# A change to a kernel

A Trainium2 kernel in Tile. Each change is traced through the code before it is run; then its result is given, and at the end why.

## The inputs

From the reference program:

~~~python
D_MODEL = 1024
BATCH = 1
SEQ = 512
DEPTH = 1
RET_HEADS = 4
RET_DK = 64
RET_DV = 128
RET_QK = RET_HEADS * RET_DK
RET_V = RET_HEADS * RET_DV
CHUNK = 128
FOX_HEADS = 8
FOX_DH = 64
FOX_W = FOX_HEADS * FOX_DH
Q_BLOCK = 128
D_FF = -(-8 * D_MODEL // (3 * 256)) * 256
ROPE_BASE = 10000.0
EPS = 1e-6
IN_SIZES = (RET_QK, RET_QK, RET_V, RET_V, FOX_W, FOX_W, FOX_W, FOX_HEADS, D_MODEL, D_MODEL)
IN_COLS = sum(IN_SIZES)
kernel_name = "hybrid_retention_fox_gated_block"
_drawn_inputs = setup_inputs
def setup_inputs(seed: int = 0) -> dict:
    key = jax.random.key(seed)
    ks = jax.random.split(key, 16)
    f32 = jnp.float32
    nrm = lambda k, shp: jax.random.normal(k, shp, f32)
    L = DEPTH
    return {
        "x": nrm(ks[0], (BATCH, SEQ, D_MODEL)),
        "g_mix": 1.0 + 0.02 * nrm(ks[1], (L, D_MODEL)),
        "w_in": nrm(ks[2], (L, D_MODEL, IN_COLS)) * D_MODEL ** -0.5,
        "b_forget": 1.0 + 0.5 * nrm(ks[3], (L, FOX_HEADS)),
        "g_ret_norm": 1.0 + 0.02 * nrm(ks[4], (L, RET_V)),
        "w_ret_o": nrm(ks[5], (L, RET_V, D_MODEL)) * RET_V ** -0.5,
        "g_fox_q": 1.0 + 0.02 * nrm(ks[6], (L, FOX_DH)),
        "g_fox_k": 1.0 + 0.02 * nrm(ks[7], (L, FOX_DH)),
        "w_fox_o": nrm(ks[8], (L, FOX_W, D_MODEL)) * FOX_W ** -0.5,
        "w_out": nrm(ks[9], (L, D_MODEL, D_MODEL)) * D_MODEL ** -0.5,
        "g_ffn": 1.0 + 0.02 * nrm(ks[10], (L, D_MODEL)),
        "w_gate": nrm(ks[11], (L, D_MODEL, D_FF)) * D_MODEL ** -0.5,
        "w_up": nrm(ks[12], (L, D_MODEL, D_FF)) * D_MODEL ** -0.5,
        "w_down": nrm(ks[13], (L, D_FF, D_MODEL)) * D_FF ** -0.5,
    }
def setup_inputs(seed=0):
    import zlib
    import numpy as np
    out = dict(_drawn_inputs(seed))
    spreads = {}
    factors = {'g_mix': 3.226, 'g_ret_norm': 8.0, 'g_fox_q': 8.0, 'g_fox_k': 8.0, 'g_ffn': 11.645}
    for name, (base, spread) in spreads.items():
        noise = np.random.default_rng([zlib.crc32(name.encode()), seed]).standard_normal(out[name].shape)
        drawn = base * np.exp(spread * noise) if base else spread * noise
        out[name] = __import__('jax').numpy.asarray(drawn.astype(out[name].dtype))
    for name, factor in factors.items():
        out[name] = (out[name] * factor).astype(out[name].dtype)
    return out
~~~

## The kernel

This version passes the check below. Parts that the changes do not touch are left out, as marked.

~~~python
from contextlib import ExitStack
import numpy as np
import concourse.bass as bass
import concourse.tile as tile
from concourse import mybir
from concourse._compat import with_exitstack
F32 = mybir.dt.float32
F32R = mybir.dt.float32r
I32 = mybir.dt.int32
BF16 = mybir.dt.bfloat16
AF = mybir.ActivationFunctionType
ALU = mybir.AluOpType
AX = mybir.AxisListType
P = 128
D = 1024
S = 512
NT = S // P
NK = D // P
RH, RDK, RDV = 4, 64, 128
FH, FD = 8, 64
DFF = 2816
NF = DFF // P
EPS = 1e-6
MM3 = 3 / 2400.0
WARM = 8 * (512,) + 3 * (128,)
NEG = -1e30
PAD_CST, PAD_FTOK, PAD_SM = 104, 104, 32
C_GMIX = 0
C_GFFN = C_GMIX + NK
C_BF = C_GFFN + NK
C_GQ = C_BF + FH
C_GK = C_GQ + 1
C_ZETA = C_GK + 1
C_GCH = C_ZETA + RH
C_EARLY = C_GCH + 2
T_ID = 0
T_TRI = T_ID + P
T_MASK = T_TRI + P
C_TAB = T_MASK + P
C_COS = 0
C_SIN = C_COS + NT * 2 * 32
C_DEC = C_SIN + NT * 2 * 32
C_GRET = C_DEC + RH * P
C_XI = C_GRET + RH * RDV
C_LATE = C_XI + 2 * P
@with_exitstack
def block_kernel(ctx: ExitStack, tc, x, xT, c_early, c_tab, c_late, w_qf, w_tok, w_vg, w_a, w_y, w_o, w_gu, w_gl, w_dn, w_dh, out):
    nc = tc.nc
    PS = bass.MemoryType.PSUM
# ... lines 50 to 52 left out
    def after(ins, prev):
        tc.add_manual_dep(ins.ins, prev.ins.name, mybir.DependencyInfo(mybir.DependencyClass.NoSync, mybir.DependencyReason.DATA), reason="order")
    def in_order(ins):
        if pinned[0]:
            if pinned[1] is not None:
                after(ins, pinned[1])
            pinned[1] = ins
    def move(to, src):
        ins = nc.sync.dma_start(out=to, in_=src)
        if moves[0]:
            if moves[1] is not None:
                after(ins, moves[1])
            moves[1] = ins
        return ins
    moves = [False, None]
    def mm(o, **kw):
        in_order(nc.tensor.matmul(o, **kw))
    def turn(o, src):
        in_order(nc.tensor.transpose(out=o, in_=src, identity=ident))
    def f32(ap):
        return ap.bitcast(F32)
    cst = tc.alloc_tile_pool(name="cst", bufs=1, side="left")
    wp = tc.alloc_tile_pool(name="wp", bufs=1, side="left")
    ftok = tc.alloc_tile_pool(name="ftok", bufs=1, side="left")
    rtok = tc.alloc_tile_pool(name="rtok", bufs=1, side="left")
    drp = tc.alloc_tile_pool(name="drp", bufs=1, space=bass.MemoryType.DRAM)
    rwk = tc.alloc_tile_pool(name="rwk", bufs=2, side="left")
    sm = ctx.enter_context(tc.tile_pool(name="sm", bufs=2, side="right"))
    hp = tc.alloc_tile_pool(name="hp", bufs=1, side="right")
    bp = tc.alloc_tile_pool(name="bp", bufs=1, side="right")
    ps = tc.alloc_tile_pool(name="ps", bufs=2, space=PS)
    def bank(tag):
        return ps.tile([P, 512], F32, name=tag, tag=tag, bufs={"acc": 4, "sc": 2, "tp": 2}[tag])
    ce = cst.tile([P, C_EARLY], F32, name="ce")
    ss1 = cst.tile([P, NT], F32, name="ss1")
    rstd1 = cst.tile([P, NT], F32, name="rstd1")
    ones = cst.tile([P, P], F32, name="ones")
    gq = cst.tile([P, 1], F32, name="gq")
    r1 = cst.tile([P, S], F32, name="r1")
    cst.tile([P, PAD_CST], F32, name="pad")
    sm.tile([P, PAD_SM], F32, name="pad", tag="pad", bufs=1)
    warm = rwk.tile([P, 512], BF16, name="warm")
    nc.vector.memset(warm, 0.0)
    cold = sm.tile([P, 2], F32, name="cold", tag="cold", bufs=1)
    nc.gpsimd.memset(cold, 0.0)
    ctab = cst.tile([P, C_TAB], F32, name="ctab")
    ident, tri, mask = (ctab[:, o:o + P] for o in (T_ID, T_TRI, T_MASK))
    def rsqrt(dst, ss, inv_n, shape, nm, pool=None, behind=None):
        v = (pool or sm).tile(shape, F32, name=nm + "v", tag=nm + "v", bufs=1 if pool else 2)
        yi = (pool or sm).tile(shape, I32, name=nm + "y", tag=nm + "y", bufs=1 if pool else 2)
        a = (pool or sm).tile(shape, F32, name=nm + "a", tag=nm + "a", bufs=1 if pool else 2)
# ... lines 104 to 116 left out
    WU, WP = 1056, 1152
    RAW, WB, SG, PT, CBUF = 2, 3, 14, 2, 2
    RF, CF, PF, SF, LAG = (5.72, 4.64, 5.6, 4.6, 11.2), (3.0, 2.0, 2.26, 4.0), 5.9, (0.63, 0.83, 1.57, 1.4), 2
    VF, TAIL = 1.8, 2.2
    raw_pools, part_pools, turns = [wp] * RAW, [wp] * WB, [0, 0]
    def next_pool(pools, n):
        pool = pools[turns[n] % len(pools)]
        turns[n] += 1
        return pool, pools.count(pool)
    def load_w(src, width=1024):
        pool, bufs = next_pool(raw_pools, 0)
        raw = pool.tile([P, WU if pool is wp else 1024], F32, name="raw", tag="raw", bufs=bufs)
        load_w.last = move(raw[:, :width], src)
        return raw
    def split_raw(raw, width=1024):
        pool, bufs = next_pool(part_pools, 1)
        h = pool.tile([P, WP if pool is wp else 1024], F32R, name="wh", tag="wh", bufs=bufs)
        l = pool.tile([P, WP if pool is wp else 1024], F32R, name="wl", tag="wl", bufs=bufs)
        split_raw.last = (nc.scalar.copy(out=h[:, :width], in_=raw[:, :width]),
                          tt(out=l[:, :width], in0=raw[:, :width], in1=f32(h)[:, :width], op=ALU.subtract))
        return h, l
    def split_w(src, width=1024):
        h, l = split_raw(begun.pop(0) if begun else load_w(src, width), width)
        if coming:
            begun.append(load_w(*coming.pop(0)))
        return h, l
    begun, coming = [], []
    def gmix(k):
        return ce[:, C_GMIX + k:C_GMIX + k + 1]
    def gffn(k):
        return ce[:, C_GFFN + k:C_GFFN + k + 1]
    def three(o, sh, sl, mh, ml, first, last):
        mm(o, lhsT=sh, rhs=mh, start=first, stop=False)
        mm(o, lhsT=sh, rhs=ml, start=False, stop=False)
        mm(o, lhsT=sl, rhs=mh, start=False, stop=last)
    def split_ps(src, h, l):
        nc.scalar.copy(out=h, in_=src)
        tt(out=l, in0=src, in1=f32(h), op=ALU.subtract)
    xh = hp.tile([P, NK, S], F32R, name="xh")
    xl = hp.tile([P, NK, S], F32R, name="xl")
    xf = [rtok.tile([P, 4, S], F32, name="xf", tag=f"rtok{i}") for i in range(2)]
    xs = [ftok.tile([P, 2, D], F32, name="xs", tag=n) for n in ("qf", "kf")]
    raws = [wp.tile([P, WU], F32, name="raw", tag="raw", bufs=RAW) for u in range(2)]
    spare = ftok.tile([P, 2, 1024], F32, name="spare", tag="vf")
    raws += [spare[:, u, :] for u in range(2)]
    first_units = [[wp.tile([P, WP], F32R, name=n, tag=n, bufs=WB) for n in ("wh", "wl")] for u in range(4)]
    for k in range(NK):
# ... lines 164 to 170 left out
        if k == 2:
            for load in loads:
                tc.add_manual_dep(load.ins, head.ins.name, mybir.DependencyInfo(mybir.DependencyClass.Sync, mybir.DependencyReason.DATA), reason="the first two pairs of tiles come alone")
# ... lines 174 to 194 left out
    blocks = [bp.tile([P, 2, 1024], F32, name=f"blk{b}") for b in range(4)]
    def load_block(b):
        for v in range(2):
            nc.sync.dma_start(out=blocks[b][:, v, :], in_=w_vg[b, v])
# ... lines 199 to 208 left out
    cl = rtok.tile([P, C_LATE], F32, name="cl")
    nc.sync.dma_start(out=cl, in_=c_late)
    nc.gpsimd.memset(ones, 1.0)
    nc.gpsimd.tensor_scalar_mul(gq, ce[:, C_GQ:C_GQ + 1], FD ** -0.5)
    gk = ce[:, C_GK:C_GK + 1]
    def broadcast_cols(r, dst, wide=None, behind=None):
        pb = bank("tp")
        if wide is not None:
            one = nc.vector.tensor_copy(out=wide, in_=r.rearrange("p (t o) -> p t o", o=1).broadcast_to([P, NT, P]))
            if behind is not None:
                after(one, behind)
        for t in range(NT):
            if wide is None:
                rb = sm.tile([P, P], F32, name="rb", tag="rb")
                ts(out=rb, in0=ones, scalar1=r[:, t:t + 1], scalar2=None, op0=ALU.mult)
            turn(pb[:, t * P:(t + 1) * P], rb if wide is None else wide[:, t, :])
        nc.scalar.copy(out=dst, in_=pb)
    def tok_group(src, evac, cuts=(512,), done=(), behind=None):
        u = 0
        for c, w in enumerate(cuts):
            accs = [bank("acc") for _ in range(NT)]
            kpu = 1024 // (w // 256 * 256)
            for k in range(NK):
                if k % kpu == 0:
                    h, l = done[u] if u < len(done) else split_w(src(u, w * kpu), w * kpu)
                    if behind is not None and u == len(done):
                        after(split_raw.last[0], behind)
                    u += 1
# ... lines 237 to 243 left out
    def run(gen):
        for _ in gen:
            pass
    class Fill:
        def __init__(self, *gens):
            self.gens, self.debt = list(gens), 0.0
        def step(self):
            while self.gens:
                c = next(self.gens[0], None)
                if c is not None:
                    return c
                self.gens.pop(0)
            return None
        def __call__(self, us):
            self.debt += us
            while self.debt > 0:
                c = self.step()
                if c is None:
                    self.debt = 0.0
                else:
                    self.debt -= c
        def until(self, left):
            while len(self.gens) > left:
                self.step()
    def evac_to(dst, func):
        def f(t, c, acc):
            act(out=dst[:, t, :], in_=acc, func=func, scale=rstd1[:, t:t + 1])
        return f
    rz = rtok.tile([P, NT, 512], F32, name="rz", tag="rz")
    def unit(group):
        return lambda u, width: w_tok[group, u]
    B12, B11, B21, B22 = blocks
    xv = [f.rearrange("p (j o) t -> p j o t", o=2) for f in xf]
    HS = S // 2
    A11, A12, A21, A22 = ((0, 0), (1, 0), (0, HS), (1, HS))
    sums = ftok.tile([P, 2, 4, HS], F32, name="sums", tag="vf")
    def x_sum(n, p, q, op, behind=None):
        for i in range(2):
            to = sums[:, n, 2 * i:2 * i + 2, :]
            p_, q_ = (to if b is None else xv[i][:, :, b[0], b[1]:b[1] + HS] for b in (p, q))
            one = tt(out=to, in0=p_, in1=q_, op=op)
            if behind is not None:
                after(one, behind)
        h = bp.tile([P, 4, HS], F32R, name="sh", tag="sh", bufs=2)
        l = bp.tile([P, 4, HS], F32R, name="sl", tag="sl", bufs=2)
        split_to_parts(sums[:, n], h, l)
        return lambda j, tp: tuple(f[:, j, tp * P:(tp + 1) * P] for f in (h, l))
    def split_to_parts(src, h, l):
        nc.scalar.copy(out=h, in_=src)
        tt(out=l, in0=src, in1=f32(h), op=ALU.subtract)
    def x_block(b):
        return lambda j, tp: tuple(f[:, 2 * j + b[0], b[1] + tp * P:b[1] + (tp + 1) * P] for f in (xh, xl))
    def halves_of(block, add=None, behind=None):
        parts = []
        for v in range(2):
            if add is not None:
                one = tt(out=block[:, v, :], in0=block[:, v, :], in1=add[:, v, :], op=ALU.add)
                if behind is not None:
                    after(one, behind)
            parts.append(split_raw(block[:, v, :]))
        return parts
    def products(os, parts, stat, new, by_bank=False):
        steps = [(j, tp) for j in range(4) for tp in range(2)]
        for j, tp in sorted(steps, key=lambda s: s[1]) if by_bank else steps:
            h, l = parts[j // 2]
            cs = slice(j % 2 * 512, j % 2 * 512 + 512)
            sh, sl = stat(j, tp)
            for n, (a, b) in enumerate(((sh, h), (sl, h), (sh, l))):
                mm(os[tp], lhsT=a, rhs=b[:, cs], start=new and j + n == 0, stop=j == 3 and n == 2, skip_group_check=not new)
    def squares(t, behind):
        junk = ftok.tile([P, D], BF16, name="junk", tag="sq", bufs=1)
        one = act(out=junk, in_=xs[t // 2][:, t % 2, :], func=AF.Square, accum_out=ss1[:, t:t + 1])
        after(one, behind)
        return one
    def add_to(block, v, other, behind=None):
        one = tt(out=block[:, v, :], in0=block[:, v, :], in1=other[:, v, :], op=ALU.add)
        if behind is not None:
            after(one, behind)
# ... lines 322 to 325 left out
    s1 = x_sum(0, A21, A22, ALU.subtract)
    sq = squares(1, squares(0, split_raw.last[0]))
    b11_low = split_raw.last[1]
    add_to(B11, 0, B12)
    add_to(B11, 1, B12, b11_low)
    t1 = [split_raw(B11[:, 0, :])]
    after(split_raw.last[0], sq)
    sq = squares(3, squares(2, split_raw.last[0]))
    t1.append(split_raw(B11[:, 1, :]))
    after(split_raw.last[0], sq)
    t1_low = split_raw.last[1]
    us = [ftok.tile([P, 4, 512], F32, name="u", tag=n) for n in ("qf", "kf")]
# ... lines 338 to 342 left out
    def queue(ins):
        after(ins, turn_of[0])
        turn_of[0] = ins
        return ins
    def half(block, v):
        parts = split_raw(block[:, v, :])
        queue(split_raw.last[1])
        return parts
    def sum_half(block, v, other):
        queue(tt(out=block[:, v, :], in0=block[:, v, :], in1=other[:, v, :], op=ALU.add))
    def x_parts(n, p, q, op):
        for i in range(2):
            to = sums[:, n, 2 * i:2 * i + 2, :]
            p_, q_ = (to if b is None else xv[i][:, :, b[0], b[1]:b[1] + HS] for b in (p, q))
            queue(tt(out=to, in0=p_, in1=q_, op=op))
    def x_low(n):
        h = bp.tile([P, 4, HS], F32R, name="sh", tag="sh", bufs=2)
        l = bp.tile([P, 4, HS], F32R, name="sl", tag="sl", bufs=2)
        nc.scalar.copy(out=h, in_=sums[:, n])
        queue(tt(out=l, in0=sums[:, n], in1=f32(h), op=ALU.subtract))
        return lambda j, tp: tuple(f[:, j, tp * P:(tp + 1) * P] for f in (h, l))
# ... lines 364 to 370 left out
        after(nc.scalar.copy(out=us[tp][:, 3, :], in_=z_[tp]), b3_cast)
# ... lines 372 to 384 left out
    x_parts(0, None, A12, ALU.add)
    t3.append(half(B12, 1))
    products(x_, t3, s3, False)
    for tp in range(2):
        nc.scalar.copy(out=us[tp][:, 2, :], in_=x_[tp])
    b6 = [half(B22, 0)]
    s4 = x_low(0)
    b6.append(half(B22, 1))
    products(z_, b6, s4, False)
    wide = ftok.tile([P, NT, P], F32, name="wide", tag="sq", bufs=1)
    vr = rtok.tile([P, NT, 512], F32, name="vr", tag="rtok0")
    gs = rtok.tile([P, NT, 512], F32, name="gs", tag="rtok1")
# ... lines 397 to 405 left out
    def act_queue(ins):
        after(ins, turn_act[0])
        turn_act[0] = ins
    def scaled(o, bank_, t):
        act_queue(act(out=o, in_=bank_, func=AF.Copy, scale=rstd1[:, t:t + 1]))
    def gate_of(t):
        act_queue(act(out=gs[:, t, :], in_=gs[:, t, :], func=AF.Silu, scale=rstd1[:, t:t + 1]))
# ... lines 413 to 426 left out
    orp = tc.alloc_tile_pool(name="orp", bufs=1, side="right")
    sgp = tc.alloc_tile_pool(name="sgp", bufs=1, side="right")
    orh = orp.tile([P, RH, S], F32R, name="orh")
    orl = orp.tile([P, RH, S], F32R, name="orl")
# ... lines 431 to 437 left out
    fox = {}
    def ret_rotate(t):
        z5 = rz[:, t, :].rearrange("p (a h s d) -> p a h s d", a=2, h=RH, s=2)
        z1, z2 = z5[:, :, :, 0, :], z5[:, :, :, 1, :]
        c = cosv[:, t].broadcast_to([P, 2, RH, 32])
        s = sinv[:, t].broadcast_to([P, 2, RH, 32])
        rot = rwk.tile([P, 512], F32, name="rot", tag="rot")
        r5 = rot.rearrange("p (a h s d) -> p a h s d", a=2, h=RH, s=2)
        ta = rwk.tile([P, 2, RH, 32], F32, name="ta", tag="ta", bufs=1)
        tb = rwk.tile([P, 2, RH, 32], F32, name="tb", tag="tb", bufs=1)
        first = gp.tensor_tensor(out=ta, in0=z1, in1=c, op=ALU.mult)
        if t == 0:
            tc.add_manual_dep(first.ins, last_low.ins.name, mybir.DependencyInfo(mybir.DependencyClass.Sync, mybir.DependencyReason.DATA), reason="GpSimd's part comes behind most of the sums")
        gp.tensor_tensor(out=tb, in0=z2, in1=s, op=ALU.mult)
        gp.tensor_tensor(out=r5[:, :, :, 0, :], in0=ta, in1=tb, op=ALU.subtract)
        td = rwk.tile([P, 2, RH, 32], F32, name="td", tag="ta", bufs=1)
        tcc = rwk.tile([P, 2, RH, 32], F32, name="tcc", tag="tb", bufs=1)
# ... lines 455 to 457 left out
        kz = rwk.tile([P, 256], F32, name="kz", tag="kz")
        last = gp.tensor_tensor(out=kz.rearrange("p (h d) -> p h d", h=RH), in0=rot[:, 256:512].rearrange("p (h d) -> p h d", h=RH),
                         in1=ce[:, C_ZETA:C_ZETA + RH].rearrange("p (h o) -> p h o", o=1).broadcast_to([P, RH, RDK]), op=ALU.mult)
        ret[t].update(rot=rot, kz=kz, rotated=last)
    def ret_turn(t):
        rot = ret[t]["rot"]
        rT = rwk.tile([P, 6, P], F32, name="rT", tag="rT")
        pt = bank("tp")
        for j in range(4):
            turn(pt[:, j * P:(j + 1) * P], rot[:, j * P:(j + 1) * P])
        nc.scalar.copy(out=rT[:, 0:4, :], in_=pt.rearrange("p (j q) -> p j q", j=4))
        tt(out=rT[:, 4:6, :], in0=rT[:, 0:2, :], in1=xiT, op=ALU.mult)
        ret[t].update(rT=rT)
    def ret_scores(t):
        rT, kz = ret[t]["rT"], ret[t]["kz"]
        sT = rwk.tile([P, 512], F32, name="sT", tag="sT")
        sps = [bank("tp") for e in range(2)]
        for e, sp in enumerate(sps):
            rows = slice(e * 64, (e + 1) * 64)
            for a in range(2):
                mm(sp[:, a * P:(a + 1) * P], lhsT=rT[rows, 2 + a, :], rhs=rT[rows, a, :], start=True, stop=True)
            tt(out=sT[:, e * 256:(e + 1) * 256], in0=sp[:, 0:256], in1=dec[:, e * 256:(e + 1) * 256], op=ALU.mult)
        ret[t].update(sT=sT)
        if t < NT - 1:
            kv = (ret[t - 1]["o"][0] if t else bank("sc"))[:, 256:512]
            for h in range(RH):
                rows = slice((h % 2) * 64, (h % 2 + 1) * 64)
                mm(kv[rows, (h // 2) * P:(h // 2 + 1) * P], lhsT=kz[:, h * RDK:(h + 1) * RDK], rhs=vr[:, t, h * P:(h + 1) * P], start=True, stop=True)
            sn = rwk.tile([P, 2, P], F32, name="sn", tag="sn")
            if t == 0:
# ... lines 488 to 493 left out
    def ret_values(t):
        rT, sT = ret[t]["rT"], ret[t]["sT"]
        o = [bank("sc") for e in range(2)]
        pairs = [(e, a, slice(a * P, (a + 1) * P)) for e in range(2) for a in range(2)]
        for e, a, os in pairs:
            h = 2 * a + e
            mm(o[e][:, os], lhsT=sT[:, (2 * e + a) * P:(2 * e + a + 1) * P], rhs=vr[:, t, h * P:(h + 1) * P], start=t == 0 or a == 0, stop=t == 0, skip_group_check=t > 0)
        if t:
            for e, a, os in pairs:
                rows = slice(e * 64, (e + 1) * 64)
                mm(o[e][:, os], lhsT=rT[rows, 4 + a, :], rhs=ret[t]["st"][rows, a, :], start=False, stop=True, skip_group_check=True)
        ret[t].update(o=o)
    def ret_norm(t):
        o = ret[t]["o"]
        o = [o[h % 2][:, (h // 2) * P:(h // 2 + 1) * P] for h in range(RH)]
        mv = sm.tile([P, RH, 2], F32, name="mv", tag="mv")
        bs = sm.tile([P, RH, 6], F32, name="bs", tag="bs")
        r4 = sm.tile([P, RH], F32, name="r4", tag="r4")
# ... lines 512 to 517 left out
        og = rwk.tile([P, 512], F32, name="og", tag="og")
# ... lines 519 to 522 left out
    def ret_out(t):
        og = ret[t]["og"]
        after(gp.tensor_tensor(out=gs[:, t, :], in0=gs[:, t, :], in1=gret, op=ALU.mult), ret[1]["rotated"])
        tt(out=og, in0=og, in1=gs[:, t, :], op=ALU.mult)
        pt = bank("tp")
        for h in range(RH):
            turn(pt[:, h * P:(h + 1) * P], og[:, h * P:(h + 1) * P])
        tq = slice(t * P, (t + 1) * P)
        split_ps(pt.rearrange("p (h q) -> p h q", h=RH), orh[:, :, tq], orl[:, :, tq])
    vf = ftok.tile([P, NT, FH * FD], F32, name="vf", tag="vf")
    qf = ftok.tile([P, NT, FH * FD], F32, name="qf", tag="qf")
    kf = ftok.tile([P, NT, FH * FD], F32, name="kf", tag="kf")
    fz = ftok.tile([P, NT, FH], F32, name="fz")
    def head_norm(z):
        s8 = sm.tile([P, NT, FH], F32, name="s8", tag="s8")
        def one(t):
            sq = ftok.tile([P, 512], F32, name="sq", tag="sq", bufs=1)
            act(out=sq, in_=z[:, t, :], func=AF.Square)
            nc.vector.tensor_reduce(out=s8[:, t, :], in_=sq.rearrange("p (h d) -> p h d", h=FH), axis=AX.X, op=ALU.add)
            if t == NT - 1:
                r8 = sm.tile([P, NT, FH], F32, name="r8", tag="r8")
                rsqrt(r8.rearrange("p t h -> p (t h)"), s8.rearrange("p t h -> p (t h)"), 1.0 / FD, [P, NT * FH], "n8")
                for u in range(NT):
                    z3 = z[:, u, :].rearrange("p (h d) -> p h d", h=FH)
                    gp.tensor_tensor(out=z3, in0=z3, in1=r8[:, u, :].rearrange("p (h o) -> p h o", o=1).broadcast_to([P, FH, FD]), op=ALU.mult)
                normed.append(z)
        return one
    normed = []
    qnorm, knorm = head_norm(qf), head_norm(kf)
    def evac_qf(t, c, acc):
        sc = rstd1[:, t:t + 1]
        act(out=qf[:, t, c * 256:c * 256 + 256], in_=acc[:, 0:256], func=AF.Copy, scale=sc)
        if c:
            fox["fz"] = stt(out=fz[:, t, :], in0=acc[:, 256:264], scalar=sc, in1=ce[:, C_BF:C_BF + FH], op0=ALU.mult, op1=ALU.add)
            qnorm(t)
    def evac_kf(t, c, acc):
        act(out=kf[:, t, :], in_=acc, func=AF.Copy, scale=rstd1[:, t:t + 1])
        knorm(t)
    def fox_bias(h):
        cb = fwk.tile([P, S], F32, name="cb", tag="cb", bufs=CBUF)
        move(cb, cd[h:h + 1, :].broadcast_to([P, S]))
        return cb
    ra, rb = slice(0, FD), slice(FD, P)
    TRI, PSQ = (0, 3, 5, 6), 2
    def turn_heads(z, ts_=range(NT)):
        if 0 in ts_:
            turn_heads.sq = rtok.tile([P, 4, 4, NT, 32], F32, name="zsq", tag="rz")
        for t in ts_:
            nc.vector.transpose(out=turn_heads.sq.rearrange("p b a t j -> p a b t j")[:, :, :, t, :], in_=z[:, t, :].rearrange("p (a b j) -> p a b j", a=4, b=4))
    def put_heads(z, sq, name):
        zd = drp.tile([4, 32, 4, 512], F32, name="zd", tag="zd" + name)
        zt = z.rearrange("p t f -> p (t f)").rearrange("p (u c j) -> p u c j", c=4, j=32)
        for c in range(4):
            put = nc.sync.dma_start(out=zd[:, :, c, :].rearrange("b j x -> j b x"), in_=sq[32 * c:32 * c + 32].rearrange("p b a t j -> p b (a t j)"))
            after(put, load_w.last)
        for c in range(4):
            nc.sync.dma_start(out=zt[:, :, c, :], in_=zd[:, :, c, :].rearrange("b j (u i) -> (b j) u i", i=32))
    def turn_q():
        if normed and "rotated" in ret[NT - 1]:
            if "q" not in fox:
                turn_heads(qf)
            elif fox["q"] == 2:
                put_heads(qf, turn_heads.sq, "q")
            fox["q"] = fox.get("q", 0) + 1
    def fox_prep(a, e, part):
        r, o = ((ra, rb), (rb, ra))[e]
        z, g = ((kf, gk), (qf, gq))[part]
        zr, gr = z[r, a, :], g[r]
        h = fwk.tile([P, S], F32R, name=("tk", "tq")[part], tag=f"{('tk', 'tq')[part]}{e}", bufs=1)
        act(out=h[r], in_=zr, func=AF.Copy, scale=gr)
        to = h[o] if part else kls[e][r]
        stt(out=to, in0=zr, scalar=gr, in1=f32(h)[r], op0=ALU.mult, op1=ALU.subtract)
        fox[("k", "q")[part], e] = h
    def fox_twice(e):
        r, o = ((ra, rb), (rb, ra))[e]
        move(f32(fox["k", e])[o], f32(fox["k", e])[r])
    def fox_scores(a, e, i):
        tq, tk, kl = fox["q", e], fox["k", e], kls[e]
        if i == NT - 1:
            fox["cb"] = fox["bias"].pop(0)
            if e == 0:
                fox["rs", a] = sm.tile([P, 2, NT], F32, name="rs", tag="rs", bufs=2)
        cb = fox["cb"]
        n = (i + 1) * P
        m = max(n, 256)
        qs = slice(i * P, n)
        gp.tensor_tensor(out=cb[:, qs], in0=cb[:, qs], in1=mask, op=ALU.add)
        sc = bank(("sc", "tp")[i % 2])
        mm(sc[:, :m], lhsT=tq[:, qs], rhs=tk[:, :m], start=True, stop=False)
        mm(sc[:, :m], lhsT=tq[:, qs], rhs=kl[:, :m], start=False, stop=True)
        pr = fwk.tile([P, n], F32, name="pr", tag=f"pr{i}", bufs=1)
        nm = sm.tile([P, 1], F32, name="nm", tag="nm", bufs=4)
        nc.vector.tensor_tensor_reduce(out=pr[:, :n], in0=cb[:, :n], in1=sc[:, :n], scale=-1.0, scalar=3e38,
                                       op0=ALU.add, op1=ALU.min, accum_out=nm)
        fox["last"] = act(out=pr[:, :n], in_=pr[:, :n], func=AF.Exp, scale=-1.0, bias=nm, accum_out=fox["rs", a][:, e, i:i + 1])
        fox["pr", a, e, i] = pr
    def fox_turn(a, e, i):
        if i == NT - 1:
            fox["sq"] = fwk.tile([P, 4, 10, 32], F32, name="psq", tag="psq", bufs=PSQ)
        pr, to = fox["pr", a, e, i], fox["sq"].rearrange("p b c j -> p c b j")
        squares_ = pr.rearrange("p (k b j) -> p k b j", b=4, j=32)
        for k0, k1, step in ((0, min(i, 1), 3), (2, i, 1)):
            if k1 >= k0:
                c = TRI[k0] + i
                nc.vector.transpose(out=to[:, c:c + (k1 - k0) * step + 1:step], in_=squares_[:, k0:k1 + 1])
    def fox_put(a, e):
        pd = fox["pd"] = drp.tile([4, 32, 4, 320], F32, name="pd", tag=f"pd{e}")
        move(pd.rearrange("g m b x -> (g m) (b x)"), fox["sq"].rearrange("p b c j -> p (b c j)"))
        if e:
            ri = sm.tile([P, 2, NT], F32, name="ri", tag="ri", bufs=2)
            nc.vector.reciprocal(out=ri, in_=fox["rs", a])
            rd = fox["rd"] = drp.tile([2, NT, P], F32, name="rd", tag="rd")
            move(rd.rearrange("e i p -> p e i"), ri)
    def fox_get(a, e):
        pT = fox["pT", a, e] = fwk.tile([P, 4, 320], F32, name="pT", tag="pT", bufs=PT)
        for b in range(4):
            move(pT[32 * b:32 * b + 32], fox["pd"][:, :, b, :].rearrange("g m x -> m g x"))
        if e:
            rw = fox["rw", a] = fwk.tile([P, S], F32, name="rw", tag="rw", bufs=1)
            for h, rows in enumerate((ra, rb)):
                move(rw[rows], fox["rd"][h:h + 1].rearrange("o i p -> o (i p)").broadcast_to([FD, S]))
    def fox_values(a):
        av = bank("sc")
        o = av.rearrange("p (g i j) -> p g i j", g=4, i=NT)
        for k in range(NT):
            c = TRI[k] + k
            for e in range(2):
                mm(o[e * FD:(e + 1) * FD, :, k:, :].rearrange("p g i j -> p g (i j)"), lhsT=vf[:, k, (2 * a + e) * FD:(2 * a + e + 1) * FD],
                   rhs=fox["pT", a, e][:, :, 32 * c:32 * (c + NT - k)], start=k == 0, stop=k == NT - 1)
        o = o.rearrange("p g i j -> p i g j")
        tt(out=o, in0=o, in1=fox["rw", a].rearrange("p (i g j) -> p i g j", i=NT, g=4), op=ALU.mult)
        h, l = (f[:, a, :].rearrange("p (i g j) -> p i g j", i=NT, g=4) for f in (ofh, ofl))
        split_ps(o, h, l)
    def feat(src, nu, mh, ml, evac):
        accs = [bank("acc") for _ in range(2)]
        for k in range(4 * nu):
            if k % 4 == 0:
                h, l = split_w(src(k // 4))
            for m2 in range(2):
                fs = slice(k % 4 * 256 + m2 * P, k % 4 * 256 + m2 * P + P)
                three(accs[m2], h[:, fs], l[:, fs], mh[:, k, :], ml[:, k, :], k == 0, k == 4 * nu - 1)
                if k == 4 * nu - 1:
                    evac(m2, accs[m2])
                yield S * MM3
    sig = {}
    def gates(mp, which=(0, 1)):
        for g in which:
            def evac(m2, acc):
                sg = sgp.tile([P, S], F32, name="sg", tag="sg", bufs=SG)
                tt(out=sg, in0=acc, in1=r1, op=ALU.mult)
                sig[g, 2 * mp + m2] = sg
            yield from feat(lambda u: w_a[g, mp, u], 2, xh, xl, evac)
    def y_ret(mp):
        def evac(m2, acc):
            s0 = sig[0, 2 * mp + m2]
            after(act(out=s0, in_=s0, func=AF.Sigmoid), fox["last"])
            tt(out=s0, in0=acc, in1=s0, op=ALU.mult)
        yield from feat(lambda u: w_y[0, mp], 1, orh, orl, evac)
# ... lines 681 to 718 left out
    fa = ftok.tile([P, NT * FH], F32, name="fa")
    lf = ftok.tile([P, NT, FH], F32, name="lf")
    lff = lf.rearrange("p t h -> p (t h)")
    stt(out=fa, in0=fzf, scalar=-1.0, in1=fzf, op0=ALU.mult, op1=ALU.max)
    act(out=fa, in_=fa, func=AF.Exp, scale=-1.0)
    act(out=fa, in_=fa, func=AF.Ln, bias=1.0)
    stt(out=lff, in0=fzf, scalar=0.0, in1=fa, op0=ALU.min, op1=ALU.subtract)
    lp = ftok.tile([P, NT - 1, FH], F32, name="lp")
# ... lines 727 to 730 left out
    cps = bank("tp")
    mm(cps[:, :NT * FH], lhsT=tri, rhs=lff, start=True, stop=False)
    mm(cps[:, FH:NT * FH], lhsT=ones, rhs=lp.rearrange("p t h -> p (t h)"), start=False, stop=True)
    cs = ftok.tile([P, NT, FH], F32, name="cs")
    ftok.tile([P, PAD_FTOK], F32, name="pad")
    nc.vector.tensor_copy(out=cs, in_=cps[:, 0:NT * FH].rearrange("p (t h) -> p t h", t=NT))
    put_heads(kf, turn_heads.sq, "k")
    rwk.release()
    rtok.release()
    fill(CF[1])
    pc = bank("tp")
    for t in range(NT):
        turn(pc[0:FH, t * P:(t + 1) * P], cs[:, t, :])
    cT = ftok.tile([FH, S], F32, name="cT", tag="sq", bufs=1)
    nc.vector.tensor_scalar_mul(cT, pc[0:FH, :], -1.0)
    cd = drp.tile([FH, S], F32, name="cd")
    nc.sync.dma_start(out=cd, in_=cT)
    fwk = tc.alloc_tile_pool(name="fwk", bufs=2, side="left")
    ofp = tc.alloc_tile_pool(name="ofp", bufs=1, side="right")
    kls = [fwk.tile([P, S], F32R, name="kl", tag=f"kl{e}", bufs=1) for e in range(2)]
# ... lines 751 to 753 left out
    moves[0] = True
    fox["bias"] = [fox_bias(0)]
    for part in range(2):
        fox_prep(0, 0, part)
    fill(CF[3])
    fox_twice(0)
    fox["bias"].append(fox_bias(1))
    fill(PF)
    ofh = ofp.tile([P, 4, S], F32R, name="ofh")
    ofl = ofp.tile([P, 4, S], F32R, name="ofl")
    chain = [(a, e, i) for a in range(4) for e in range(2) for i in reversed(range(NT))]
    for s in range(len(chain) + 6):
        a, n = s // 8, s % 8
        if n < 2 and a < 4:
            fox_prep(a, 1, n)
        if n in (4, 5) and a < 3:
            fox_prep(a + 1, 0, n - 4)
        if n == 2 and a < 4:
            fox_twice(1)
        if n == 6 and a < 3:
            fox_twice(0)
        if s < len(chain):
            fox_scores(*chain[s])
            if n in (1, 5) and 2 * a + n // 4 + 2 < FH:
                fox["bias"].append(fox_bias(2 * a + n // 4 + 2))
        if n == 5 and a:
# ... lines 780 to 783 left out
        if n == 6 or n == 2 and a:
            fox_put(*chain[s - 6 + 3][:2])
        if n == 7 or n == 3 and a:
            fox_get(*chain[s - 7 + 3][:2])
        if LAG <= s < len(chain) + LAG:
            fox_turn(*chain[s - LAG])
        fill(SF[chain[s][2]] if s < len(chain) else TAIL)
    moves[0] = False
    pinned[0] = False
    fwk.release()
    ftok.release()
    mgp = tc.alloc_tile_pool(name="mgp", bufs=1, side="left")
    mgh = mgp.tile([P, NK, S], F32R, name="mgh")
    mgl = mgp.tile([P, NK, S], F32R, name="mgl")
    fill.until(0)
    for mp in range(4):
        if mp == 3:
            run(gates(mp, (1,)))
        ys = []
        run(feat(lambda u: w_y[1, mp], 1, ofh, ofl, lambda m2, acc: ys.append(acc)))
        for m2 in range(2):
            m = 2 * mp + m2
# ... lines 806 to 815 left out
    HT = S // 2
    xp = tc.alloc_tile_pool(name="xp", bufs=1, side="right")
    x1 = xp.tile([P, NK, S], F32, name="x1")
    xfh = [xp.tile([P, 7, HT], F32R, name="xfh", tag=f"xfh{j}") for j in range(4)]
    xfl = [xp.tile([P, 7, HT], F32R, name="xfl", tag=f"xfl{j}") for j in range(4)]
    s4 = xp.tile([P, 4, HT], F32, name="s4", tag="s4")
    wq = tc.alloc_tile_pool(name="wq", bufs=1, side="right")
    tmp = tc.alloc_tile_pool(name="tmp", bufs=1, side="left")
# ... lines 824 to 828 left out
    def split_x(j, at, f):
        cast = nc.scalar.copy(out=xfh[j][:, at, :], in_=f)
        tt(out=xfl[j][:, at, :], in0=f, in1=f32(xfh[j])[:, at, :], op=ALU.subtract)
        return cast
    def x_sums(j):
        fx = tmp.tile([P, 7, HT], F32, name="fx", tag="fx")
        for m2 in range(2):
            act(out=fx[:, 2 * m2:2 * m2 + 2, :], in_=x1[:, 2 * j + m2, :].rearrange("p (s t) -> p s t", s=2), func=AF.Copy, scale=gffn(2 * j + m2))
        tt(out=fx[:, S1, :], in0=fx[:, A21, :], in1=fx[:, A22, :], op=ALU.subtract)
        tt(out=fx[:, S2, :], in0=fx[:, S1, :], in1=fx[:, A11, :], op=ALU.subtract)
        tt(out=fx[:, S3, :], in0=fx[:, A11, :], in1=fx[:, A21, :], op=ALU.subtract)
        tt(out=s4[:, j, :], in0=fx[:, S2, :], in1=fx[:, A12, :], op=ALU.add)
        split_x(j, slice(S1, S3 + 1), fx[:, S1:S3 + 1, :])
    for mp in range(4):
        def evac_o(m2, acc):
# ... lines 844 to 851 left out
            else:
                sq2 = tmp.tile([P, S], F32, name="sq2", tag="sq2")
                act(out=sq2, in_=xn, func=AF.Square)
                gp.tensor_tensor(out=sqs, in0=sqs, in1=sq2, op=ALU.add)
        for n, _ in enumerate(feat(lambda u: w_o[mp, u], 2, mgh, mgl, evac_o)):
            if n == 8 and mp:
                x_sums(mp - 1)
    B12, B11, B21, B22 = range(4)
    GROUPS = [512] * 5 + [256]
    ring, fq = [0], None
    def pair_tile(pool, dt, name, tag):
        return pool.tile([P, 2, 1024], dt, name=name, tag=tag)
    def load_group(g, which):
        w = GROUPS[g]
        for b in which:
            block = pair_tile(fq if b == B21 and g % 2 else wq, F32, f"b{b}", "b2f" if b == B21 and g % 2 else f"b{b}")
            raws[g][b] = [block[:, v, :2 * w] for v in range(2)]
            for v in range(2):
                nc.sync.dma_start(out=raws[g][b][v], in_=w_gu[g, b, v] if w == 512 else w_gl[b, v])
    def ring_parts():
        i = ring[0] % 3
        ring[0] += 1
        hl = pair_tile(fq if i == 2 else wq, F32R, "ps", f"r{i}")
        return [hl[:, v, :] for v in range(2)]
    def part(raw, pinned_=True):
        w2 = raw.shape[-1]
        h, l = (f[:, :w2] for f in ring_parts())
        part.cast = nc.scalar.copy(out=h, in_=raw)
        low = tt(out=l, in0=raw, in1=f32(h), op=ALU.subtract)
        if pinned_:
            queue(low)
        else:
            turn_of[0] = low
        return h, l
    def sum_of(g, b, c, v):
        queue(tt(out=raws[g][b][v], in0=raws[g][b][v], in1=raws[g][c][v], op=ALU.add))
        return raws[g][b][v]
    def sums_in_parts(g, b, c):
        return [part(f) for f in [sum_of(g, b, c, v) for v in range(2)]]
    def gu(os, parts, slot, new, w, by=1):
        steps = [(j, tp) for j in range(4) for tp in range(2)]
        for j, tp in sorted(steps, key=lambda s: (s[0] // by, s[1], s[0])):
            h, l = parts[j // 2]
            cs = slice(j % 2 * w, j % 2 * w + w)
            sh, sl = (f[j][:, slot, tp * P:(tp + 1) * P] for f in (xfh, xfl))
            for n, (a, b) in enumerate(((sh, h), (sl, h), (sh, l))):
                mm(os[tp][:, :w], lhsT=a, rhs=b[:, cs], start=new and j + n == 0, stop=j == 3 and n == 2, skip_group_check=not new)
    HALF = 8
    parts_of = {}
    def h_tile(k):
        return pf[:, :, k, :]
    def prepare(k):
# ... lines 904 to 913 left out
        if n % 4 == 2:
            prepare.hl = wq.tile([P, 4, S], F32R, name="hl", tag="b2")
        hl = (xp.tile([P, 2, S], F32R, name="hl", tag="s4") if n % 4 == 0 else fq.tile([P, 2, S], F32R, name="hl", tag="b2f") if n % 4 == 1
# ... lines 917 to 923 left out
    def p_sums(j):
        fx = wq.tile([P, 4, HT], F32, name="fx", tag="b1")
        a11, a21, a12, a22 = (pf[:, s2, 2 * j + m2, :] for m2 in range(2) for s2 in range(2))
        after(tt(out=fx[:, 0, :], in0=a21, in1=a22, op=ALU.subtract), prepare.low)
        tt(out=fx[:, 1, :], in0=fx[:, 0, :], in1=a11, op=ALU.subtract)
        tt(out=fx[:, 2, :], in0=a11, in1=a21, op=ALU.subtract)
        tt(out=fx[:, 3, :], in0=fx[:, 1, :], in1=a12, op=ALU.add)
        after(split_x(j, A11, a11), prepare.last)
        split_x(j, slice(A12, A22 + 1), h_tile(2 * j + 1))
        split_x(j, slice(S1, S3 + 1), fx[:, 0:3, :])
        split_x(j, S4, fx[:, 3, :])
# ... lines 935 to 943 left out
    fq = tc.alloc_tile_pool(name="fq", bufs=1, side="left")
    fq.tile([P, 64], F32, name="pad")
# ... lines 946 to 949 left out
    def put_h(g, cs):
        for c in cs:
            pb = bank("tp")
            for t in range(NT):
                turn(pb[:, t * P:(t + 1) * P], hs[g][t][:, c * P:(c + 1) * P])
            nc.scalar.copy(out=h_tile(4 * g + c), in_=pb.rearrange("p (s t) -> p s t", s=2))
    SQUARES = range(5)
    def turn_squares(g, t, pinned_=True):
        to = squares[g, t // 2].rearrange("p b c t j -> p c b t j")[:, :, :, t % 2, :]
        turned = nc.vector.transpose(out=to, in_=hs[g][t].rearrange("p (c b j) -> p c b j", c=4, b=4))
        return queue(turned) if pinned_ else turned
    def place_of_squares(g, half):
        squares[g, half] = xp.tile([P, 4, 4, 2, 32], F32, name="squares", tag="s4")
    def put_squares(g, half, which=range(16)):
        for i in which:
            a, b = i // 4, i % 4
            to = pf[32 * b:32 * b + 32, half, 4 * g:4 * g + 4, :].rearrange("p c (t a j) -> p (c t) a j", t=2, a=4)
            nc.sync.dma_start(out=to[:, :, a, :], in_=squares[g, half][32 * a:32 * a + 32, b].rearrange("p c t j -> p (c t) j"))
    squares = {}
    us_all = [fq.tile([P, 4, 512], F32, name=f"us{tp}", tag=f"us{tp}") for tp in range(2)]
    pinned[0] = True
    for g, w in enumerate(GROUPS):
        def u_(tp, slot):
            if w == 512:
                return us_all[tp][:, slot, :]
            return us_all[tp][:, 1 + slot // 2 * 2, slot % 2 * w:slot % 2 * w + w]
        x_, z_, y_ = [bank("acc") for _ in range(2)], [bank("acc") for _ in range(2)], [bank("sc") for _ in range(2)]
        def keep(slot, os, behind=None):
            for tp in range(2):
                copy = nc.scalar.copy(out=u_(tp, slot), in_=os[tp][:, :w])
                if behind:
                    after(copy, behind)
        if g == 0:
# ... lines 983 to 988 left out
            fp = tc.alloc_tile_pool(name="fp", bufs=1, side="left")
            pf = fp.tile([P, 2, NF, HT], F32, name="pf")
        else:
# ... lines 992 to 999 left out
            keep(0, x_, part.cast)
        if g + 1 < len(GROUPS):
            load_group(g + 1, (B21,))
        gu(z_, parts, S1, True, w)
# ... lines 1004 to 1014 left out
        def gate_0():
            for tp in range(2):
                queue(tt(out=u_(tp, 0), in0=y_[tp][:, :w], in1=u_(tp, 0), op=ALU.add))
                act(out=u_(tp, 0), in_=u_(tp, 0), func=AF.Silu, scale=rstd2[:, tp:tp + 1])
# ... lines 1019 to 1073 left out
    def whole(k, ms):
        h, l, ph, pl = parts_of[k]
        for m in ms:
            fs = slice(m * P, (m + 1) * P)
            three(accs[m], h[:, fs], l[:, fs], ph, pl, k == HALF, k == NF - 1)
            if k == NF - 1:
                tt(out=x1[:, m, :], in0=accs[m], in1=x1[:, m, :], op=ALU.add)
# ... lines 1081 to 1086 left out
    for k in range(HALF + 2, NF):
        prepare(k)
        if k - HALF - 2 in (0, 2):
            half = (k - HALF - 2) // 2
            name = ("xfh", "xfl")[half]
            squares[SQUARES[-1], half] = xp.tile([P, 7, HT], F32, name="squares", tag=name + "3")[:, 0:4, :].rearrange("p b (c t j) -> p b c t j", c=4, t=2)
            for t in range(2):
                after(turn_squares(SQUARES[-1], 2 * half + t, False), prepare.low)
        if k - HALF - 2 in (0, 4):
# ... lines 1096 to 1098 left out
            (xfh, xfl)[half][3] = xp.tile([P, 7, HT], F32R, name=name, tag=name + "3")
# ... lines 1100 to 1102 left out
    WT = {"raw": (4, F32, (fq, "us0"), (wq, "b3")), "ah": (3, F32R, (wq, "b1"), (fq, "b2f")), "al": (3, F32R, (fq, "r2"), (wq, "r1")), "t": (4, F32, (wq, "b0")),
          "c0": (4, F32R, (wq, "r0")), "c1": (4, F32R, (wq, "b2"))}
    seen = {}
    def wtile(name):
        n, dt, *places = WT[name]
        i = seen.get(name, 0)
        seen[name] = i + 1
        pool, tag = places[i % len(places)]
        return pool.tile([P, n, 512], dt, name=name, tag=tag)
    def split_to(src, tags):
        if len(tags) == 1:
            hl = wtile(tags[0])
            h, l = hl[:, 0:2, :], hl[:, 2:4, :]
        else:
            h, l = wtile(tags[0]), wtile(tags[1])
        split_to.last = nc.scalar.copy(out=h, in_=src), tt(out=l, in0=src, in1=f32(h), op=ALU.subtract)
        return h, l
# ... lines 1120 to 1134 left out
    def product(o, w, slot, new, js=range(4)):
        (h, l), i = w
        for j in js:
            fs = slice(j * P, (j + 1) * P)
            for n, (st, mv) in enumerate(((h, xfh), (h, xfl), (l, xfh))):
                first = new and j == 0 and n == 0
                mm(o, lhsT=st[:, i, fs], rhs=mv[j][:, slot, :], start=first, stop=j == 3 and n == 2, skip_group_check=not new)
# ... lines 1142 to 1159 left out
    def quarters(q, y, z, u):
        tt(out=q[:, 0, :], in0=y, in1=u[:, 0, :], op=ALU.add)
        tt(out=q[:, 2, :], in0=z, in1=u[:, 1, :], op=ALU.subtract)
        tt(out=q[:, 3, :], in0=u[:, 3, :], in1=u[:, 2, :], op=ALU.subtract)
    u2 = fq.tile([P, 2, 4, HT], F32, name="u2", tag="us1")
    def u_tile():
        turns_u[0] += 1
        return u2[:, turns_u[0] % 2]
# ... lines 1168 to 1173 left out
        rows = [out[m * P:(m + 1) * P, :] for m in (2 * g, 2 * g + 1)]
# ... lines 1175 to 1183 left out
        def put(i):
            nc.sync.dma_start(out=rows[i // 2][:, i % 2 * HT:i % 2 * HT + HT], in_=o[:, i, :])
        product(x, w["B11"], A11, True)
        product(z, w["T1"], S1, True)
        after(put_x, tt(out=u[:, 0, :], in0=x, in1=xq[:, 0, :], op=ALU.add))
# ... lines 1189 to 1211 left out
def _constants():
# ... lines 1213 to 1219 left out
    def rope(a):
        a = a.astype(f).reshape(NT, P, half).transpose(1, 0, 2)
        return np.stack([a, a * f(RDK ** -0.5)], 2).reshape(P, NT * 2 * half)
    diff = idx[None, :] - idx[:, None]
    dec = [np.where(diff >= 0, ex(np.maximum(diff, 0) * lg[h]), 0).astype(f) for h in range(RH)]
    xi = np.stack([np.concatenate([np.tile(ex((idx + f(1)) * lg[2 * a + e]), (RDK, 1)) for e in range(2)]) for a in range(2)], 1).reshape(P, 2 * P)
# ... lines 1226 to 1234 left out
_CONST = _constants()
_OUTS = [((D, S), "float32")]
def _layout(i):
    a = {k: np.asarray(v) for k, v in i.items()}
    f = np.float32
    early = np.concatenate([
        a["g_mix"][0].reshape(NK, P).T, a["g_ffn"][0].reshape(NK, P).T,
        np.broadcast_to(a["b_forget"][0], (P, FH)),
        np.tile(a["g_fox_q"][0], 2)[:, None], np.tile(a["g_fox_k"][0], 2)[:, None], _CONST["zeta"], _CONST["gch"]], 1)
# ... lines 1244 to 1246 left out
    def tok(m):
        return m.reshape(4, 2, P, m.shape[1]).transpose(0, 2, 1, 3).reshape(4, P, -1)
    def fm(m):
        k, n = m.shape
        return m.reshape(k // 512, 4, P, n // 256, 256).transpose(3, 0, 2, 1, 4).reshape(n // 256, k // 512, P, 1024)
    def halves(m):
        k, n = m.shape
        v = m.reshape(k // 256, 2, P, n // 256, 2, P)
        v = np.stack([v[:, 0, :, :, 1], v[:, 0, :, :, 0], v[:, 1, :, :, 0], v[:, 1, :, :, 1]])
        return v.transpose(3, 2, 0, 1, 4).reshape(n // 256, P, 4, k // 2)
    def pair_blocks(a0, a1):
        v = np.stack([m.reshape(2, 2, 2, P, -1)[:, :, o] for o, m in ((0, a1), (0, a0), (1, a0), (1, a1))])
        return v.transpose(0, 1, 3, 2, 4).reshape(4, 2, P, -1)
# ... lines 1260 to 1280 left out
def kernel(**inputs):
# ... lines 1282 to 1285 left out
    for name, v in _layout(inputs).items():
        arrays[f"in_{name}_dram"] = v
        args.append(nc.dram_tensor(f"in_{name}_dram", v.shape, mybir.dt.from_np(v.dtype), kind="ExternalInput").ap())
    for i, (shape, dtype) in enumerate(_OUTS):
        args.append(nc.dram_tensor(f"out_{i}_dram", shape, mybir.dt.from_np(np.dtype(dtype)), kind="ExternalOutput").ap())
# ... lines 1291 to 1295 left out
~~~

## The check

Each version is built for the chip and then run in the instruction-level simulator with its race detector on. The run must end, and the outputs must be finite and agree with the reference within bounds. A version can fail by a data race, a semaphore race, a deadlock, NaN or inf, wrong values, a read of memory that it has not written, or a refusal by the build. The simulator fills memory that was never written with NaN and refuses most reads of bytes that still belong to an earlier tile. Tile gives a tile its slot at its first write; tiles of one tag take their slots in the order in which the code first writes them, while other ready work may be reordered; a deadlock over slots is found when the kernel is built. The race detector takes semaphore waits and drains, with what follows from them, as order. Queue order serves between TensorE's matmuls and transposes, except in the row-tile case below; on another engine it does not order a compute instruction's write after an earlier compute instruction's read, whatever the distance. It also counts as data races, when nothing orders them, two engines on one PSUM bank and 32-partition quadrant, reads included; two matmuls from different row tiles of one tiling mode into one bank and quadrant; and two Pool instructions in which different Q7 cores both read or both write the same 16 partitions, the cores being counted from each operand's start partition. A wait on an engine's compute instruction covers its earlier compute instructions. Most reads of SBUF or PSUM bytes last written under another tensor's name are refused, padding included.

## Change 1, to the kernel above

~~~diff
--- before.py
+++ after.py
@@ -115,7 +115,7 @@
     for n in WARM:
         mm(bank("tp")[:, :n], lhsT=warm[:, 0:P], rhs=warm[:, :n], start=True, stop=True)
     WU, WP = 1056, 1152
-    RAW, WB, SG, PT, CBUF = 2, 3, 14, 2, 2
+    RAW, WB, SG, PT, CBUF = 2, 3, 14, 2, 3
     RF, CF, PF, SF, LAG = (5.72, 4.64, 5.6, 4.6, 11.2), (3.0, 2.0, 2.26, 4.0), 5.9, (0.63, 0.83, 1.57, 1.4), 2
     VF, TAIL = 1.8, 2.2
     raw_pools, part_pools, turns = [wp] * RAW, [wp] * WB, [0, 0]
@@ -762,29 +762,29 @@
     ofh = ofp.tile([P, 4, S], F32R, name="ofh")
     ofl = ofp.tile([P, 4, S], F32R, name="ofl")
     chain = [(a, e, i) for a in range(4) for e in range(2) for i in reversed(range(NT))]
-    for s in range(len(chain) + 6):
+    for s in range(len(chain) + 8):
         a, n = s // 8, s % 8
         if n < 2 and a < 4:
             fox_prep(a, 1, n)
         if n in (4, 5) and a < 3:
             fox_prep(a + 1, 0, n - 4)
-        if n == 2 and a < 4:
-            fox_twice(1)
-        if n == 6 and a < 3:
-            fox_twice(0)
         if s < len(chain):
             fox_scores(*chain[s])
-            if n in (1, 5) and 2 * a + n // 4 + 2 < FH:
-                fox["bias"].append(fox_bias(2 * a + n // 4 + 2))
-        if n == 5 and a:
+        if n == 1 and a < 4:
+            fox_twice(1)
+        if n == 5 and a < 3:
+            fox_twice(0)
+        if n in (1, 5) and 2 * a + n // 4 + 2 < FH:
+            fox["bias"].append(fox_bias(2 * a + n // 4 + 2))
+        if n == 7 and a:
             fill(VF)
             if a == 1:
                 fill.until(8)
             fox_values(a - 1)
-        if n == 6 or n == 2 and a:
-            fox_put(*chain[s - 6 + 3][:2])
-        if n == 7 or n == 3 and a:
-            fox_get(*chain[s - 7 + 3][:2])
+        if n == 7 and a < 4 or n == 3 and a:
+            fox_put(*chain[s - 7 + 3][:2])
+        if n in (1, 5) and a:
+            fox_get(*chain[s - 9 + 3][:2])
         if LAG <= s < len(chain) + LAG:
             fox_turn(*chain[s - LAG])
         fill(SF[chain[s][2]] if s < len(chain) else TAIL)
~~~

### Trace

1. The diff in order.
   - CBUF goes from 2 to 3: tag "cb" in `fwk` gets a third [P, 512] F32 slot.
   - The loop runs to `len(chain) + 8`, so s = 0..39.
   - `fox_twice(1)` and `fox_twice(0)` move from n = 2 and 6 to n = 1 and 5, behind `fox_scores`. They touch tk1 and tk0.
   - `fox_bias` leaves the `s < len(chain)` guard and follows the twice.
   - `fox_values(a - 1)` moves from n = 5 to n = 7 (an "sc" bank, pT, rw).
   - `fox_put` moves from n = 6/2 to n = 7/3 (fox["sq"], the DRAM tile pd, ri, rd).
   - `fox_get` moves from n = 7/3 to n = 1/5 of the following group (pT, rw).
   - `fox_turn` stays at LAG = 2, after put and get in the body.

2. Space, bytes per partition.
   - New `fwk`: tk/tq 8192, kl 4096, cb 6144, pr 5120, psq 10240, pT 10240, rw 2048, which is 46080.
   - Left below it: cst 4736, wp 36096, ftok 27648. The left side totals 114560.
   - Right without sm: hp 32768, orp 16384, sgp 28672, ofp 16384, which is 94208. The sum is 208768 plus sm.
   - Earlier phase, unchanged: left 68480 plus rtok 31744 (three 8192 and cl 7168) plus rwk 26624 gives 126848. Right is hp 32768 plus bp 49152 (four blocks of 8192, sh and sl 16384). That is also 208768 plus sm.
   - The printed tiles therefore reach the same peak already met before the change. Some tiles may lie in omitted lines, but nothing printed makes the new phase larger.

3. Bias slots. Does `fox_bias(2)` at s = 1 jam the `moves` chain? Bias 0 is popped at s = 0 and used to s = 3; bias 1 waits for s = 4. Bias 2 takes the third slot at once. At s = 5, bias 3 needs the slot of bias 0, last read at s = 3. For a = 3, `2 * a + 2` is 8, not below FH; a = 4 gives 10. Removing the `s < len(chain)` guard adds no load.

4. The moved `fox_twice`. At n = 1, `fox_prep(a, 1, 0)` (n = 0) has written tk1[r], which the copy reads. Scores of e = 1 start at n = 4. At n = 5, tk0 of a+1 was written at n = 4, after the last e = 0 scores of a at n = 3. The first reader is n = 0 of a+1. Each copy has its producer earlier in the code and its consumer later.

5. Index arithmetic of put and get.
   - n = 7 (s = 8a+7): `chain[s - 4]` = chain[8a+3] = (a, 0).
   - n = 3: chain[8a-1] = (a-1, 1).
   - get at n = 1: `chain[s - 6]` = chain[8a-5] = (a-1, 0). At n = 5: chain[8a-1] = (a-1, 1).
   - Last trips: put (3,1) at s = 35, get (3,0) at s = 33, get (3,1) at s = 37, values(3) at s = 39. All heads are covered, and `a < 4` stops a put at s = 39.

6. pd and rd. `fox_get` uses fox["pd"], rebound by each put. Put (a,0) at 8a+7 is followed by get (a,0) at 8a+9, then put (a,1) at 8a+11 and get at 8a+13. The binding is the matching one each time; rd is set at 8a+11 and read at 8a+13.

7. The source of the put. `fox_put` does not take its squares by (a, e); it reads the current binding: `move(pd.rearrange(...), fox["sq"].rearrange("p b c j -> p (b c j)"))`. The binding changes in `fox_turn`: `if i == NT - 1: fox["sq"] = fwk.tile(...)`. Does the new position still meet the right tile?
   - chain[0..3] is (0,0,3)..(0,0,0), and chain[4] is (0,1,3).
   - Turns: s = 2 binds tile T0 for (0,0); s = 3, 4, 5 fill it. At s = 6 `fox_turn(0,1,3)` binds T1.
   - Before the change, put (0,0) ran at s = 6, ahead of that turn in the body, so it saw T0 complete.
   - Now put (0,0) runs at s = 7. fox["sq"] is already T1, and the s = 7 turn (0,1,2) comes after the put.

8. What T1 holds at s = 7. Only i = 3 has been turned. With TRI = (0, 3, 5, 6): k0 = 0, k1 = 1, step 3 writes c = 3 and 6; k0 = 2, k1 = 3 writes c = 8 and 9. Blocks 0, 1, 2, 4, 5 and 7 are not written under T1. The put reads all `(b c j)`, that is 4 × 10 × 32 columns. The later turns i = 2, 1, 0 come after the read in program order, so the tracked dependency makes them wait for the DMA. They cannot supply the bytes.

9. What lies in those bytes. psq has bufs 2, and T1 is its second slot's first tile, so no earlier psq tile filled it. `fwk` starts where rtok and rwk stood (68480 upward), so the unwritten blocks carry released tiles' bytes or none. Either way, T1's read covers bytes not written under its name, which the simulator refuses.

10. Later trips repeat it. Put (0,1) at s = 11 comes after s = 10 bound T2 for (1,0), of which only i = 3 is written; T2 reuses T0's slot, holding an earlier tile's bytes. At the end, put (3,1) at s = 35 sees the right tile, as no turn binds after s = 30.

11. Does something stop earlier, at build? T1's slot is free at first write. T2 at s = 10 needs T0's slot, whose accessors, the turns of s = 2 to 5, all precede it; T0 is never put. pT has two slots: get (1,0) at s = 17 follows values(0) at s = 15, and rw likewise has its reader before its next write. The `moves` chain follows code order, and put at s = 7 waits on turn (0,1,3), which depends on scores at s = 4. No cycle shows. `ret_scores`, `prepare` and others are partly unseen but are not involved in this path.

12. Weighing. The rebinding of fox["sq"] before the put is certain on every schedule and first met at the s = 7 DMA. Wrong probabilities would follow only if that read were let through. The forecast is a refused read of memory not written under that tile.

Verdict before the run: it reads memory that it has not written, or goes out of bounds (chance of passing: 3 in 100).

### Result

The version read memory that it had not written, or went out of bounds.

~~~text
RuntimeError: Attempt to read data for sbuf tensor psq_1961 (id: 279) accessed memory that's potentially conflicting with
  - warm_92 (line 94, id: 12)
  - zsq_1659 (line 569, id: 224)
~~~

## Trying a fix

Steps 7 to 9 found it. psq_1961 (id 279) is the tile whose bytes `fox_put` reads; warm_92 (line 94, id 12) and zsq_1659 (line 569, id 224) are released tiles named under it. The put needs the squares of its own (a, e).

~~~diff
--- before.py
+++ after.py
@@ -619,6 +619,6 @@
     def fox_turn(a, e, i):
         if i == NT - 1:
-            fox["sq"] = fwk.tile([P, 4, 10, 32], F32, name="psq", tag="psq", bufs=PSQ)
-        pr, to = fox["pr", a, e, i], fox["sq"].rearrange("p b c j -> p c b j")
+            fox["sq", a, e] = fwk.tile([P, 4, 10, 32], F32, name="psq", tag="psq", bufs=PSQ)
+        pr, to = fox["pr", a, e, i], fox["sq", a, e].rearrange("p b c j -> p c b j")
         squares_ = pr.rearrange("p (k b j) -> p k b j", b=4, j=32)
         for k0, k1, step in ((0, min(i, 1), 3), (2, i, 1)):
@@ -628,5 +628,5 @@
     def fox_put(a, e):
         pd = fox["pd"] = drp.tile([4, 32, 4, 320], F32, name="pd", tag=f"pd{e}")
-        move(pd.rearrange("g m b x -> (g m) (b x)"), fox["sq"].rearrange("p b c j -> p (b c j)"))
+        move(pd.rearrange("g m b x -> (g m) (b x)"), fox["sq", a, e].rearrange("p b c j -> p (b c j)"))
         if e:
             ri = sm.tile([P, 2, NT], F32, name="ri", tag="ri", bufs=2)
~~~

Each put now reads the tile its own four turns filled, blocks 0 to 9. Two psq slots suffice: T0 is put at s = 7 and T2 takes its slot at s = 10; the same spacing of three trips holds for every later pair. No space is added. The put of each tile precedes the slot's next writer in the `moves` order, so no cycle arises. The residual risk is a fault in the moved gets or values, or in left-out fill lines, that the refused read hid. Chance of passing: 88 in 100.

The patched version passed the check.

The pass confirms that keying the squares by (a, e) cures the refused read; the patched version was not run on a chip. It adds no order and gives up no part of the change. The single keys `fox["pd"]` and `fox["rd"]` remain, safe while each get precedes the next put. The forecast's "precedes the slot's next writer in the `moves` order" is false: that writer is `nc.vector.transpose`, outside `moves`, held back by the tile dependency.

## Why change 1 failed

The rule comes from the check: most reads of SBUF or PSUM bytes last written under another tensor's name are refused, and the put's read of the SBUF tile psq was one of them. What protected these lines before the change was code order alone: `fox_put` stood ahead of the `fox_turn` that rebinds the key in the same trip. A chip would be harmed too (not run): stale bytes and the wrong head's blocks would go through `pd` and `pT` into the value matmuls.

The trace in hindsight. Steps 7 and 8 hold and decided the case. Step 9's claim that `fwk` lies over `rtok` and `rwk` is borne out by the message, which names one tile from each pool; its start at 68480 rests on the recount alone. The sum of 208768 plus `sm` recounts on both sides of the change. The result shows that no build refusal or slot cycle came first, which steps 2 and 11 had argued from printed lines. Step 6 holds in the patched version, which leaves the `pd` and `rd` bindings as they were and passes. The later wrong puts of step 10 were not seen in the run.

To carry over. When a call is moved past other calls, within a loop trip or across trips, follow every Python name or dictionary key that it reads instead of receiving as an argument, and check which call last rebound it before the new place.
